# A change to a kernel

A Trainium2 kernel in Tile. Each change is traced through the code before it is run; then its result is given, and at the end why.

## The inputs

From the reference program:

~~~python
D_MODEL = 2048
BATCH = 1
SEQ = 256
DEPTH = 2
N_MIXERS = 2
N_S5_LAYERS = (DEPTH + N_MIXERS - 1) // N_MIXERS
N_ATTN_LAYERS = DEPTH // N_MIXERS
S5_GROUP = 16
S5_GROUPS = D_MODEL // S5_GROUP
S5_STATE = 64
S5_DIRS = 2
S5_DT_MIN = 1e-3
S5_DT_MAX = 1e-1
HEAD_DIM = 64
N_Q_HEADS = D_MODEL // HEAD_DIM
N_KV_HEADS = 4
GQA_GROUP = N_Q_HEADS // N_KV_HEADS
WINDOW = 128
BLOCK = 128
ROPE_THETA = 10000.0
D_FF = 4 * D_MODEL
NORM_EPS = 1e-6
NEG_INF = -1e30
kernel_name = "hybrid_s5_swa_sqrelu_encoder"
~~~

The reference program's inputs, by name, type and shape:

~~~text
x: float32 [1, 256, 2048]
positions: int32 [1, 256]
s5_norm: float32 [1, 2048]
s5_a_re: float32 [1, 2, 128, 64]
s5_a_im: float32 [1, 2, 128, 64]
s5_log_step: float32 [1, 2, 128]
s5_b_re: float32 [1, 2, 128, 64, 16]
s5_b_im: float32 [1, 2, 128, 64, 16]
s5_c_re: float32 [1, 2, 128, 16, 64]
s5_c_im: float32 [1, 2, 128, 16, 64]
s5_d: float32 [1, 2048]
s5_w_glu_a: float32 [1, 2048, 2048]
s5_w_glu_b: float32 [1, 2048, 2048]
attn_norm: float32 [1, 2048]
attn_w_qkv: float32 [1, 2048, 2560]
attn_q_gain: float32 [1, 64]
attn_k_gain: float32 [1, 64]
attn_sink: float32 [1, 32]
attn_w_o: float32 [1, 2048, 2048]
mlp_norm: float32 [2, 2048]
mlp_w_up: float32 [2, 2048, 8192]
mlp_w_down: float32 [2, 8192, 2048]
~~~

## The kernel

This version passes the check below. Parts that the changes do not touch are left out, as marked.

~~~python
import math
from contextlib import ExitStack
import numpy as np
import concourse.bass as bass
import concourse.tile as tile
from concourse import mybir
from concourse.masks import make_identity
F32 = mybir.dt.float32
F32R = mybir.dt.float32r
I32 = mybir.dt.int32
AF = mybir.ActivationFunctionType
ALU = mybir.AluOpType
AX = mybir.AxisListType
P = 128
D = 2048
L = 256
FF = 8192
G = 128
T = 4
NC = L // T
KT = D // P
EPS = 1e-6
KQ = ((0, 1, 2, 3), (0, 1, 2, 3))
NEG = -1e30
HS = ((0, 5, 6, 7, 12, 13, 14, 15, 16), (1, 9, 10, 11, 19, 20, 21, 22, 23))
OT = 0.2
PF, EE, ER = 1, 6, 0.3
SB, SC = 0, 1
EK = {1: 7, 3: 6, 5: 5, 6: 4}
GM, GL, GA, GC = 1, 2, 3, 6
WP = range(9, 33)
QH = ("v", "vv", "vv", "v") + ("vv", "g") * 8
UH = ("vv", "vv", "gggg", "vv", "vv")
OH = ("v",) * 16
class Arena:
    def __init__(self, pool, bounds):
        self.pool, self.live = pool, {}
        self.slots = [[lo, hi, None, None] for lo, hi in zip(bounds, bounds[1:])]
    def get(self, name, shape, dtype=F32, top=False, at=None, lo=0):
        size = -(-int(np.prod(shape)) // 32) * 32
        kind = F32R if dtype == F32R else F32
        fits = []
        for s in self.slots:
            regs = sorted(r for r in self.live.values() if s[0] <= r[0] < s[1])
            if regs and s[2] != kind:
                continue
            end = max(s[0], lo)
            for a, b in regs + [(s[1], s[1])]:
                if at is not None:
                    if end <= at and at + size <= a:
                        fits.append((s, at))
                elif a - end >= size:
                    fits.append((s, a - size if top else end))
                end = max(end, b)
        assert fits and name not in self.live, (name, size, at, self.live)
        s, at = fits[-1 if top else 0]
        if s[2] != kind:
            tag = "slot%d" % s[0]
            s[2], s[3] = kind, self.pool.tile([P, s[1] - s[0]], kind, name=tag, tag=tag)
        self.live[name] = (at, at + size)
        at -= s[0]
        v = s[3][:, at:at + int(np.prod(shape))]
        if dtype != kind:
            v = v.bitcast(dtype)
        if len(shape) > 1:
            ax = "abcdef"[:len(shape)]
            v = v.rearrange("p (%s) -> p %s" % (" ".join(ax), " ".join(ax)), **dict(zip(ax, shape)))
        return v
    def free(self, *names):
        for n in names:
            for k in [k for k in self.live if k == n or k.startswith(n + "#")]:
                del self.live[k]
    def ring(self, name, n, shape, dtype=F32, at=None, lo=0):
        size = -(-int(np.prod(shape)) // 32) * 32
        return Ring([self.get("%s#%d" % (name, i), shape, dtype, at=None if at is None else at + i * size, lo=lo)
                     for i in range(n)])
class Ring:
    def __init__(self, tiles):
        self.tiles, self.i = tiles, -1
    def next(self):
        self.i = (self.i + 1) % len(self.tiles)
        return self.tiles[self.i]
class Scope:
    def __init__(self, ar, name, bufs, lo=0):
        self.ar, self.name, self.bufs, self.rings, self.lo = ar, name, bufs, {}, lo
    def reserve(self, name, n, dtype=F32, bufs=None):
        if name not in self.rings:
            self.rings[name] = self.ar.ring(self.name + "." + name, bufs or self.bufs, [n],
                                            F32R if dtype == F32R else F32, lo=self.lo)
    def tile(self, shape, dtype, name, bufs=None):
        n = int(np.prod(shape[1:]))
        self.reserve(name, n, dtype, bufs)
        t = self.rings[name].next()[:, :n]
        if dtype not in (F32, F32R):
            t = t.bitcast(dtype)
        if len(shape) > 2:
            ax = "abcdef"[:len(shape) - 1]
            t = t.rearrange("p (%s) -> p %s" % (" ".join(ax), " ".join(ax)), **dict(zip(ax, shape[1:])))
        return t
    def close(self):
        for n in self.rings:
            self.ar.free(self.name + "." + n)
def interleave(main, *others):
    others = [[g, r, 0.0] for g, r in others]
    for _ in main:
        for o in list(others):
            o[2] += o[1]
            while o[2] >= 1:
                o[2] -= 1
                if next(o[0], o) is o:
                    others.remove(o)
                    break
    for o in others:
        for _ in o[0]:
            pass
def later(g, n):
    for _ in range(n):
        yield
    yield from g
def steps(g, n):
    for _ in range(n):
        next(g, None)
def early(g, n):
    for _ in range(3 * n):
        yield next(g, None)
def drain(g):
    for _ in g:
        pass
class Kernel:
    def __init__(self, ctx, tc, d):
        self.ctx, self.tc, self.nc, self.d = ctx, tc, tc.nc, d
        nc = tc.nc
        self.const = ctx.enter_context(tc.tile_pool(name="const", bufs=1))
        self.ps = ctx.enter_context(tc.tile_pool(name="ps", bufs=8, space=bass.MemoryType.PSUM))
        self.small = ctx.enter_context(tc.tile_pool(name="small", bufs=2))
        self.ident = self.const.tile([P, P], F32, name="ident")
        make_identity(nc, self.ident)
        self.ones = self.const.tile([P, P], F32, name="ones")
        nc.vector.memset(self.ones, 1.0)
        self.ar = Arena(self.const, [0, 7168, 13312, 15360, 19456, 23552, 31744, 39936, 44032, 48128, 49664, 52224])
    def bank(self):
        return self.ps.tile([P, 512], F32, name="bank")
    def rsqrt_steps(self, y, v, n):
        e = self.nc.vector
        hv = self.small.tile([P, n], F32, name="rs_h")
        t = self.small.tile([P, n], F32, name="rs_t")
        e.tensor_scalar(y.bitcast(I32), v.bitcast(I32), -0.5, 1597463007.0, op0=ALU.mult, op1=ALU.add)
        e.tensor_scalar_mul(hv, v, -0.5)
        for _ in range(3):
            if n == 1:
# ... lines 151 to 157 left out
    def rsqrt(self, y, v, n):
        drain(self.rsqrt_steps(y, v, n))
    def exp_steps(self, out, x, n, pool, r, res=None):
        v = self.nc.vector
        k = pool.tile([P, n], F32, name="ex_k")
        e = pool.tile([P, n], I32, name="ex_e")
        xc = pool.tile([P, n], F32, name="ex_x")
# ... lines 165 to 184 left out
    def sincos_steps(self, s, c, x, n, pool, k=None):
        nc, v = self.nc, self.nc.vector
        k = pool.tile([P, n], F32, name="sc_k") if k is None else k
        r = pool.tile([P, n], F32, name="sc_r")
        h = pool.tile([P, n], F32, name="sc_h")
# ... lines 190 to 211 left out
    def sincos(self, *a):
        drain(self.sincos_steps(*a))
    def cmul(self, e, o, a, b, t):
        e.tensor_mul(t[0], a[0], b[0])
        e.tensor_mul(t[1], a[1], b[1])
        e.tensor_sub(o[0], t[0], t[1])
        e.tensor_mul(t[0], a[0], b[1])
        e.tensor_mul(t[1], a[1], b[0])
        e.tensor_add(o[1], t[0], t[1])
    def s5_setup(self):
        nc, d, ar = self.nc, self.d, self.ar
        v, g, a, pe = nc.vector, nc.gpsimd, nc.scalar, nc.tensor
        prm = ar.get("prm", [3, G], at=45568)
        nc.sync.dma_start(prm, d["prm"])
# ... lines 226 to 241 left out
        rstd = self.small.tile([P, T], F32, name="rstd")
        def norm():
            ss = tp.tile([P, 2, T], F32, name="ss")
            for h in range(2):
                for t in range(T):
                    a.activation(sq[:, :32], xc[:, h, :, t, :], AF.Square, accum_out=ss[:, h, t:t + 1])
                yield
            sps = self.bank()
            for h in range(2):
                pe.matmul(sps[:, :T], lhsT=dd, rhs=ss[:, h], start=(h == 0), stop=(h == 1))
            ms = tp.tile([P, T], F32, name="ms")
            v.tensor_scalar(ms, sps[:, :T], 1.0 / D, EPS, op0=ALU.mult, op1=ALU.add)
            for h in range(2):
                gb = gn[:, h].rearrange("p (g o c) -> p g o c", g=32, o=1).broadcast_to([P, 32, T, 16])
                g.tensor_mul(xc[:, h], xc[:, h], gb)
            self.ms = ms
        def scale(h):
            for t in range(T):
                xb = xc[:, h, :, t, :].rearrange("p g (o c) -> p g o c", o=1).broadcast_to([P, 32, 2, 16])
                o = u2[h].rearrange("p g x (t c) -> p g x t c", t=T)[:, :, :, T - 1 - t, :]
                a.mul(o, xb, rstd[:, t:t + 1])
                yield
        def utrans(h):
            for i in range(0, 32, 4):
                yield
                b = self.bank()
                for j in range(4):
                    pe.transpose(b[:, j * P:(j + 1) * P], u2[h][:, i + j].rearrange("p x c -> p (x c)"), self.ident)
                a.copy(self.u[h][:, i:i + 4].rearrange("p g r c -> p (g r c)"), b)
        def u_scale():
            with self.tc.issue_after(self.evac.ins):
                drain(scale(1))
            ar.free("xc")
        def u_trans(h):
            drain(utrans(h))
            ar.free("u2%d" % h)
        def tables():
            are, aim, lst = prm[:, 0], prm[:, 1], prm[:, 2]
            tb4 = self.bank().rearrange("p (k g) -> p k g", k=4)
            mag, xr, xi, sn, cs = (tp.tile([P, G], F32, name=n) for n in ("mag", "xr", "xi", "sn", "cs"))
            step = tb4[:, 0]
            lam = self.lam = tb.tile([P, 2, 5, G], F32, name="lam")
            t2 = self.t2 = tb.tile([P, 2, 5, G], F32, name="t2")
# ... lines 285 to 294 left out
        def powers():
            lam, t2 = self.lam, self.t2
            for o, x, n in ((2, 1, 1), (3, 1, 2)):
                ov, av = lam[:, :, o:o + n], lam[:, :, x:x + n]
                br, bi = (lam[:, i:i + 1, x + n - 1:x + n].broadcast_to([P, 2, n, G]) for i in range(2))
                tv = t2[:, :, 0:n]
                v.tensor_mul(ov, av, br)
                v.tensor_mul(tv, av, bi)
                v.tensor_sub(ov[:, 0], ov[:, 0], tv[:, 1])
                v.tensor_add(ov[:, 1], ov[:, 1], tv[:, 0])
            H = P // 2
            tab = self.tab
            for lo in (0, H):
                s = slice(lo, lo + H)
                lr = lam[s, 0, 1:T + 1][:, ::-1] if lo else lam[s, 0, 1:T + 1]
                li = lam[s, 1, 1:T + 1][:, ::-1] if lo else lam[s, 1, 1:T + 1]
                a.copy(tab[s, 1], lr)
                v.scalar_tensor_tensor(tab[s, 0], lr, -1.0, li, op0=ALU.mult, op1=ALU.subtract)
                v.tensor_sub(tab[s, 2], li, lr)
            tabp = [self.bank()[:, :n * T * H].rearrange("p (k t g) -> p k t g", k=n, t=T) for n in (2, 1)]
            a.copy(tabp[0], tab[:, :2, :, :H])
            a.copy(tabp[1], tab[:, 2:, :, :H])
            self.tabp = [tabp[0][:, 0], tabp[0][:, 1], tabp[1][:, 0]]
            lb = self.lb = self.bank().rearrange("p (r q g) -> p r q g", r=2, q=2)
            for r, q, i, sg in ((0, 0, 0, 1.0), (0, 1, 1, 1.0), (1, 0, 1, -1.0), (1, 1, 0, 1.0)):
                a.mul(lb[:, r, q], lam[:, i, 4], sg)
# ... lines 321 to 326 left out
        def out_tables():
            H = P // 2
# ... lines 329 to 331 left out
            den, nr = (tp.tile([P, G], F32, name=n) for n in ("step", "mag"))
            f = tb.tile([P, 2, G], F32, name="f")
            g.tensor_mul(t0, are, are)
            g.tensor_mul(t1, aim, aim)
            g.tensor_add(den, t0, t1)
            v.reciprocal(den, den)
            g.tensor_scalar_add(nr, lam[:, 0, 1], -1.0)
            ni = lam[:, 1, 1]
            g.tensor_mul(t0, nr, are)
            g.tensor_mul(t1, ni, aim)
            g.tensor_add(t0, t0, t1)
            g.tensor_mul(f[:, 0], t0, den)
            g.tensor_mul(t0, ni, are)
            g.tensor_mul(t1, nr, aim)
            g.tensor_sub(t0, t0, t1)
            g.tensor_mul(f[:, 1], t0, den)
            yield
            fl = tb.tile([P, 2, T, G], F32, name="fl")
            fb = [f[:, i:i + 1].broadcast_to([P, T, G]) for i in range(2)]
            self.cmul(g, (fl[:, 0], fl[:, 1]), (lam[:, 0, :T], lam[:, 1, :T]), fb, (t2[:, 0, :T], t2[:, 1, :T]))
            yield
# ... lines 353 to 362 left out
    def s5_a(self, h):
        nc, d = self.nc, self.d
        v, g, a, pe = nc.vector, nc.gpsimd, nc.scalar, nc.tensor
        H = P // 2
        e = v if h == 0 else g
        u, tab = self.u[h], self.tab
        def statein(b, pin):
            for i in range(0, 8, 4):
                bk = self.bank()
                for j in range(4):
                    gl = b * 8 + i + j
                    for ri in range(2):
                        for dr in range(2):
                            uu = u[:, gl // 2, gl % 2, :] if dr == 0 else u[:, gl // 2, gl % 2, ::-1]
                            c = (4 * ri + j) * NC
                            pe.matmul(bk[dr * H:(dr + 1) * H, c:c + NC],
                                      lhsT=pin[i // 4][:, j, ri, dr * H:(dr + 1) * H], rhs=uu, start=True, stop=True)
                o = self.states(h, b)[:, :, :, i:i + 4].rearrange("p k r g -> p r g k")
# ... lines 381 to 383 left out
                else:
                    self.evac = a.copy(o, bv)
        prev = None
        for b in range(8):
# ... lines 388 to 393 left out
            for k, src in ((0, bc[:, 1]), (1, bs), (2, bc[:, 0])):
                tb = self.tabp[k][:, :, g0:g0 + 8] if h == 0 else tab[:, k, :, g0:g0 + 8]
                tb = tb.rearrange("p t (g o) -> p g t o", o=1).broadcast_to([P, 8, T, 16])
                sb = src.rearrange("p g (o c) -> p g o c", o=1).broadcast_to([P, 8, T, 16])
                e.tensor_mul(q[:, :, k], tb, sb)
                yield
            pin = [self.r_pin.next(), None]
            for i in range(0, 8, 2):
                if i == 4:
# ... lines 403 to 408 left out
                    pin[1] = self.r_pin.next()
                bk = self.bank()
                for j in range(2):
                    qf = q[:, i + j].rearrange("p k t c -> p (k t c)")
                    for ri in range(2):
                        pe.transpose(bk[:, (2 * j + ri) * P:(2 * j + ri + 1) * P], qf[:, ri * H:ri * H + P], self.ident)
                po = pin[i // 4][:, i % 4:i % 4 + 2].rearrange("p g r c -> p (g r c)")
                if h == 0 and i % 4:
                    v.tensor_copy(po, bk)
                else:
                    self.evac = a.copy(po, bk)
                yield
            prev = (b, pin)
        statein(*prev)
        yield
    def states(self, h, b):
        return self.st[h][:, :, :, b * 8:(b + 1) * 8]
    def s5_scan(self, h):
        v = self.nc.vector
        n, st, t = 64, self.st[h], self.sct
        lb = self.lb[:, :, :, h * n:(h + 1) * n]
        xy = self.bank()[:, :4 * n].rearrange("p (r q g) -> p r q g", r=2, q=2)
        for k in range(1, NC):
            yield v.tensor_mul(xy, lb, st[:, k - 1].rearrange("p r (o g) -> p r o g", o=1).broadcast_to([P, 2, 2, n]))
            yield v.tensor_add(t, xy[:, 0], st[:, k])
            yield v.tensor_add(st[:, k], xy[:, 1], t)
    def s5_expand_steps(self, e, h, b, at):
# ... lines 436 to 439 left out
        E = self.ex[h, b] = self.ar.get("E%d%d" % (h, b), [8, 2 * T, 16], at=at)
        w = self.wt
        for dr in range(2):
            o = E[:, :, T * dr:T * dr + T, :]
            yield
            for k, dst in ((0, o), (1, w)):
                tb = self.ta[:, k, g0:g0 + 8, dr * T:dr * T + T].rearrange("p g (s o) -> p g s o", o=1).broadcast_to([P, 8, T, 16])
                cb = bc[:, k, :, dr, :].rearrange("p g (o c) -> p g o c", o=1).broadcast_to([P, 8, T, 16])
                e.tensor_mul(dst, tb, cb)
            e.tensor_add(o, o, w)
    def s5_expand(self, *a):
        drain(self.s5_expand_steps(*a))
    def s5_kern(self, h, b, at=None):
# ... lines 453 to 456 left out
        E = self.ex[h, b]
        if (h, m) not in self.tp:
            self.tp[h, m] = self.ar.get("tp%d%d" % (h, m), [16, 64], at=at)
        bk = self.bank()
        o = bk.rearrange("p (g t c) -> p g t c", g=8, t=T)
        w = bz[:, :544]
        sk = bz[:, 544:672].rearrange("p (g c) -> p g c", g=8)
        def mm(q, g, t, lhsT, rhs, start=False, stop=False):
            self.km = nc.tensor.matmul(o[q * 32:(q + 1) * 32, g, t], lhsT=lhsT, rhs=rhs, start=start, stop=stop, skip_group_check=True)
# ... lines 466 to 481 left out
        x = b % 2 * 8
        self.kev = nc.scalar.copy(self.tp[h, m][:, x:x + 8].rearrange("p g c -> p (g c)"), bk)
    def s5_shift(self, h, b, eng):
        a = self.nc.scalar
        H = P // 2
        so = self.so[h, b] = self.r_so.next()
        sv = self.states(h, b).rearrange("p k r g -> p g r k")
        for ri, cp in ((0, a.copy), (1, eng)):
            s = slice(ri * H, (ri + 1) * H)
            cp(so[s, :, 0, 1:NC], sv[0:H, :, ri, 0:NC - 1])
            cp(so[s, :, 1, 0:NC - 1], sv[H:P, :, ri, 0:NC - 1][:, :, ::-1])
    def s5_inner(self, h, m):
        H = P // 2
        y = self.ybk[h, m] = self.bank()
        u, tp = self.u[h], self.tp[h, m]
        for x in range(2):
            for j in range(8):
                c = (x * 4 + j // 2) * 64
                self.nc.tensor.matmul(y[j % 2 * H:(j % 2 + 1) * H, c:c + 64], lhsT=u[:, m * 8 + x * 4 + j // 2, j % 2, :], rhs=tp[:, x * 8 + j],
                                      start=(x == 0 and j < 2), stop=False, skip_group_check=True)
        self.ar.free("tp%d%d" % (h, m))
    def s5_out(self, h, b):
        pe = self.nc.tensor
        H = P // 2
        E, so, y = self.ex[h, b], self.so[h, b], self.ybk[h, b // 2]
        for j in range(0, 8, 2):
            c = ((b % 2) * 4 + j // 2) * 64
            for n in range(2):
                for r in range(2):
                    self.om = pe.matmul(y[r * H:(r + 1) * H, c:c + 64], lhsT=so[:, j + r, n, :], rhs=E[:, j + r, n * T:(n + 1) * T, :], start=False,
                              stop=(n == 1), skip_group_check=True)
        self.ar.free("E%d%d" % (h, b))
# ... lines 514 to 517 left out
    def s5_ztrans(self, h, kq):
        z = self.zt[h, kq]
        bk = self.bank()
        for t in range(T):
            self.nc.tensor.transpose(bk[:, t * P:(t + 1) * P], z[:, t], self.ident)
        bv = bk.rearrange("p (t r c) -> p r t c", t=T, r=2)
        o = [self.z[h][:, kq, :, i].rearrange("p r (t c) -> p r t c", t=T) for i in range(2)]
        self.nc.scalar.copy(o[0], bv)
        self.nc.vector.tensor_sub(o[1], bv, o[0].bitcast(F32))
    def wload(self):
        if self.wsrc:
# ... lines 529 to 536 left out
            for i, e in enumerate(how):
                c = slice(i * m, (i + 1) * m)
                self.nc.scalar.copy(hi[:, c], raw[:, c])
                (self.nc.gpsimd if e == "g" else self.nc.vector).tensor_sub(lo[:, c], raw[:, c], hi[:, c].bitcast(F32))
            self.wq.append((hi, lo))
    def wring(self, n):
        ar = self.ar
        ar.free("wraw", "whi", "wlo")
        at = ((9216, 10240), (13312, 14336, 15360), (16384, 17408, 18432)) if n < D else \
            ((19456, 21504), (7168, 9216, 11264), (13312, 15360, 17408))
        self.wr = [Ring([ar.get("%s#%d" % (m, o), [n], dt, at=o) for o in a])
                   for m, dt, a in zip(("wraw", "whi", "wlo"), (F32, F32R, F32R), at)]
    def wnext(self, ahead=1):
        while len(self.wq) < 1 + ahead and self.wsrc and not (self.wq and self.wsrc[0] is None):
            self.wload()
        return self.wq.pop(0)
    def mm3(self, out, xh, xl, wh, wl, first, last):
        pe = self.nc.tensor
        pe.matmul(out, lhsT=xh, rhs=wh, start=first, stop=False)
        pe.matmul(out, lhsT=xl, rhs=wh, start=False, stop=False)
        pe.matmul(out, lhsT=xh, rhs=wl, start=False, stop=last)
    def norm_begin(self, n):
        self.gain_src = self.d["gains"][n]
        self.act = self.ar.get("act", [KT, 2, L], F32R, at=23552)
        self.ss = self.small.tile([P, 2, 4], F32, name="ss")
    def norm_gain(self, cb):
        gain = self.tmp.tile([P, 512], F32, name="gain")
        self.nc.sync.dma_start(gain, self.gain_src[:, cb * 512:(cb + 1) * 512])
        return gain
    def norm_pre(self, cb, tt, gain, hg):
        nc = self.nc
        r = self.resid[:, tt, cb * 512:(cb + 1) * 512]
        nc.gpsimd.tensor_mul(hg, r, gain)
        sq = self.tmp.tile([P, 512], F32, name="sq")
        nc.scalar.activation(sq, r, AF.Square, accum_out=self.ss[:, tt, cb:cb + 1])
    def norm_post(self, cb, tt, hg):
        nc = self.nc
        bk = self.bank()
        for j in range(4):
            nc.tensor.transpose(bk[:, j * P:(j + 1) * P], hg[:, j * P:(j + 1) * P], self.ident)
        o = self.act[:, cb * 4:(cb + 1) * 4, :, tt * P:(tt + 1) * P]
        bv = bk.rearrange("p (k c) -> p k c", k=4)
        self.posted = (nc.scalar.copy(o[:, :, 0], bv), nc.vector.tensor_sub(o[:, :, 1], bv, o[:, :, 0].bitcast(F32)))
    def norm_end(self, tt):
        nc = self.nc
        if tt == 0:
            self.rstd = self.small.tile([P, 2], F32, name="rstd")
        ms = self.small.tile([P, 1], F32, name="ms")
        nc.vector.reduce_sum(ms, self.ss[:, tt, :], axis=AX.X)
        nc.vector.tensor_scalar(ms, ms, 1.0 / D, EPS, op0=ALU.mult, op1=ALU.add)
        self.rsqrt(self.rstd[:, tt:tt + 1], ms, 1)
    def rstd_row(self, rb):
        nc = self.nc
        bk = self.bank()
        for tt in range(2):
            dg = self.small.tile([P, P], F32, name="dg")
            nc.vector.tensor_scalar_mul(dg, self.ident, self.rstd[:, tt:tt + 1])
            nc.tensor.matmul(bk[:, tt * P:(tt + 1) * P], lhsT=self.ones, rhs=dg, start=True, stop=True)
        nc.vector.tensor_copy(rb, bk[:, :L])
    def zk(self, kt):
        return self.z[kt // 8][:, KQ[kt // 8][(kt % 8) // 2], kt % 2]
    def glu_mm(self, bk, kts):
        n = 1
        for i, kt in enumerate(kts):
            if i % n == 0:
                wh, wl = self.wnext()
                n = wh.shape[1] // 1024
                wh, wl = (w.rearrange("p (n x c) -> p n x c", n=n, x=2) for w in (wh, wl))
            for tt in range(2):
                xh, xl = (self.zk(kt)[:, j, tt * P:(tt + 1) * P] for j in range(2))
                for x in range(2):
                    self.mm3(bk[tt][x], xh, xl, wh[:, i % n, x], wl[:, i % n, x], kt == kts[0], kt == kts[-1])
            yield
    def glu_banks(self):
        return [[self.bank() for _ in range(2)] for _ in range(2)]
    def glu_early(self):
        self.part = {}
        for cb in (1, 2, 3, 0):
            bk = self.glu_banks()
            if cb:
                yield from self.glu_mm(bk, range(8))
                gp = self.part[cb] = self.ar.get("gp#%d" % cb, [2, 2, 512], lo=31744)
                for tt in range(2):
                    for x in range(2):
                        self.nc.scalar.copy(gp[:, tt, x], bk[tt][x])
            else:
                self.bk0 = bk
# ... lines 624 to 628 left out
    def glu_post(self, cb, bk):
# ... lines 630 to 633 left out
        for tt in range(2):
# ... lines 635 to 640 left out
            sg = self.tmp.tile([P, 512], F32, name="sq")
            nc.scalar.activation(sg, yb, AF.Sigmoid)
            y = self.tmp.tile([P, 512], F32, name="hg")
# ... lines 644 to 648 left out
        for tt in range(2):
            self.norm_post(cb, tt, hg[tt])
            yield
    def glu_rest(self):
        post = None
        for cb in range(4):
            bk = self.glu_banks() if cb else self.bk0
            mm = self.glu_mm(bk, range(8, KT)) if cb else self.mm0
            if post is None:
                drain(mm)
            else:
                next(mm)
                interleave(mm, (post, 0.7))
            post = self.glu_post(cb, bk)
        return post
    def mlp(self, nxt, fin):
        nc, ar = self.nc, self.ar
        pe = nc.tensor
        last = nxt is None
        pool = Scope(ar, "ml", 2, 48128)
        rb = pool.tile([P, L], F32, name="rb", bufs=1)
        hTs = [ar.get("hT#%d" % i, [n, L], at=o) for i, (n, o) in enumerate(((32, 31744), (16, 39936), (16, 44032)))]
        def hT(kt):
            return hTs[0][:, kt] if kt < 32 else hTs[kt // 16 - 1][:, kt % 16]
        act = self.act
        def up_mm(bk, wh, wl, kts):
            for kt in kts:
                pe.matmul(bk, lhsT=wh[:, kt], rhs=act[:, kt].rearrange("p x c -> p (x c)"), start=(kt == 0), stop=False)
                pe.matmul(bk[:, :L], lhsT=wl[:, kt], rhs=act[:, kt, 0], start=False, stop=(kt == KT - 1))
        def up_post(fb, bk):
            t = pool.tile([P, L], F32, name="up_t")
            nc.scalar.copy(t, bk[:, L:])
            s = pool.tile([P, L], F32, name="up_s")
            nc.vector.tensor_add(s, bk[:, :L], t)
            nc.vector.scalar_tensor_tensor(s, s, 0.0, rb, op0=ALU.max, op1=ALU.mult)
            nc.scalar.activation(hT(fb), s, AF.Square)
        def wup():
            return (w.rearrange("p (k c) -> p k c", k=KT) for w in self.wnext())
# ... lines 687 to 689 left out
        for fb in range(2):
            wh, wl = wup()
            bk = self.bank()
            up_mm(bk, wh, wl, range(12))
            early.append((bk, wh, wl))
            next(fin)
        drain(fin)
        for tt in range(2):
# ... lines 698 to 704 left out
        for fb in range(2, FF // P):
            wh, wl = wup()
            bk = self.bank()
            up_mm(bk, wh, wl, range(KT))
            if post:
                up_post(*post)
            post = (fb, bk)
        NK = FF // P
        def split(kt):
            hh = pool.tile([P, L], F32R, name="hh", bufs=3)
            hl = pool.tile([P, L], F32R, name="hl", bufs=3)
            nc.scalar.copy(hh, hT(kt))
            nc.vector.tensor_sub(hl, hT(kt), hh.bitcast(F32))
            return hh, hl
        def down(kt, tt, hh, hl, wh, wl, cbs=range(4)):
            ts = slice(tt * P, (tt + 1) * P)
            for x, w in ((hh, wh), (hl, wh), (hh, wl)):
                for cb in cbs:
                    pe.matmul(bks[tt][cb], lhsT=x[:, ts], rhs=w[:, cb * 512:(cb + 1) * 512],
                              start=(kt == 0 and w is wh and x is hh), stop=(kt == NK - 1 and w is wl))
        nx = split(0)
        w0 = self.wnext()
        up_post(*post)
        ar.free("act")
        bks = [[self.bank() for _ in range(4)] for _ in range(2)]
        pend = []
        for kt in range(NK):
# ... lines 732 to 745 left out
        ar.free("hT")
        if not last:
            self.norm_begin(nxt)
        def end(tt, cb):
            cs = slice(cb * 512, (cb + 1) * 512)
            gain = None if last else gains[:, cs]
            nc.vector.tensor_add(self.resid[:, tt, cs], self.resid[:, tt, cs], bks[tt][cb])
            if last:
                nc.sync.dma_start(self.d["out"][:, tt, cs], self.resid[:, tt, cs])
            else:
                self.norm_pre(cb, tt, gain, hx[:, tt, cb])
                if cb == 3:
                    self.norm_end(tt)
        def post(tt):
            for cb in range(4):
                self.norm_post(cb, tt, hx[:, tt, cb])
                yield
        for tt in range(2):
            n = 0 if last else len(pend) - 1
            for p in pend[:n]:
                down(p[0], tt, *p[1:])
            for cb in range(4):
                for p in pend[n:]:
                    down(p[0], tt, *p[1:], cbs=(cb,))
                end(tt, cb)
        pool.close()
        if not last:
            drain(post(0))
            return post(1)
    def attn(self, fin):
        pool = Scope(self.ar, "at", 2, 39936)
        fin = self.attn_(pool, fin)
        pool.close()
        self.ar.free("aT")
        return fin
    def attn_setup(self, pool):
        nc, d, v = self.nc, self.d, self.nc.vector
        pos = pool.tile([P, 2], I32, name="pos", bufs=1)
        fr = pool.tile([P, 32], F32, name="fr", bufs=1)
        gq = pool.tile([P, 2, 64], F32, name="gq", bufs=1)
        self.bias = pool.tile([P, 2, L], F32, name="bias", bufs=1)
        self.sink = pool.tile([P, 32], F32, name="sink", bufs=1)
        for t, n in ((pos, "pos"), (fr, "freq"), (gq, "qkg"), (self.bias, "band"), (self.sink, "sink")):
            nc.gpsimd.dma_start(t, d[n])
        pf = pool.tile([P, 2], F32, name="pf", bufs=1)
        v.tensor_copy(pf, pos)
        self.ropeA = pool.tile([P, 2, 2, 64], F32, name="ropeA", bufs=1)
        self.ropeB = pool.tile([P, 2, 2, 64], F32, name="ropeB", bufs=1)
        ang = pool.tile([P, 2, 32], F32, name="ang", bufs=1)
        sn = pool.tile([P, 64], F32, name="sn", bufs=1)
        cs = pool.tile([P, 64], F32, name="cs", bufs=1)
        for tt in range(2):
            v.tensor_scalar_mul(ang[:, tt], fr, pf[:, tt:tt + 1])
        self.sincos(sn, cs, ang.rearrange("p t f -> p (t f)"), 64, pool)
        for x in range(2):
            for tt in range(2):
                s, c = sn[:, tt * 32:(tt + 1) * 32], cs[:, tt * 32:(tt + 1) * 32]
                v.tensor_mul(self.ropeA[:, x, tt, :32], c, gq[:, x, :32])
                v.tensor_mul(self.ropeA[:, x, tt, 32:], c, gq[:, x, 32:])
                v.scalar_tensor_tensor(self.ropeB[:, x, tt, :32], s, -1.0, gq[:, x, 32:], op0=ALU.mult, op1=ALU.mult)
                v.tensor_mul(self.ropeB[:, x, tt, 32:], s, gq[:, x, :32])
    def rope(self, pool, src, n, x, tt):
        v = self.nc.vector
        t1 = pool.tile([P, n, 2, 32], F32, name="rp_a") if n == 8 else self.tmp.tile([P, n, 2, 32], F32, name="gain")
        t2 = pool.tile([P, n, 2, 32], F32, name="rp_b", bufs=1) if n == 8 else self.tmp.tile([P, n, 2, 32], F32, name="sq")
        sv = src.rearrange("p (n s c) -> p n s c", n=n, s=2)
        A = self.ropeA[:, x, tt].rearrange("p (o s c) -> p o s c", o=1, s=2).broadcast_to([P, n, 2, 32])
        B = self.ropeB[:, x, tt].rearrange("p (o s c) -> p o s c", o=1, s=2).broadcast_to([P, n, 2, 32])
        v.tensor_mul(t1, sv, A)
        v.tensor_mul(t2, sv[:, :, ::-1], B)
        self.nc.gpsimd.tensor_add(t1, t1, t2)
        return t1.rearrange("p n s c -> p (n s c)")
    def head_r(self, pool, src, n, tt, scale, name):
        nc, v = self.nc, self.nc.vector
        sq = self.tmp.tile([P, 512], F32, name="sq")
        nc.scalar.activation(sq[:, :n * 64], src, AF.Square, scale=self.rstd[:, tt:tt + 1])
        ms = self.small.tile([P, n], F32, name="hms")
        v.reduce_sum(ms, sq[:, :n * 64].rearrange("p (n c) -> p n c", n=n), axis=AX.X)
        v.tensor_scalar(ms, ms, 1.0 / 64, EPS, op0=ALU.mult, op1=ALU.add)
        r = pool.tile([P, n], F32, name=name)
        self.rsqrt(r, ms, n)
        v.tensor_scalar(r, r, self.rstd[:, tt:tt + 1], scale, op0=ALU.mult, op1=ALU.mult)
        return r
    def attn_head(self, pool, g, banks):
        nc, v, a, pe = self.nc, self.nc.vector, self.nc.scalar, self.nc.tensor
        kT, vt = self.kT, self.vt
        def stages(tt):
            s = {}
            def rot():
                s["r"] = self.head_r(pool, banks[tt], 8, tt, 0.125, "r8")
                s["q"] = self.rope(pool, banks[tt], 8, 0, tt)
            def turn():
                bk = self.bank()
                for j in range(4):
                    pe.transpose(bk[:, j * P:(j + 1) * P], s["q"][:, j * P:(j + 1) * P], self.ident)
                s["qT"] = pool.tile([P, 4, P], F32, name="qT")
                a.copy(s["qT"].rearrange("p h c -> p (h c)"), bk)
                s["sm"] = pool.tile([P, 8, L], F32, name="sm")
                s["mx"] = self.small.tile([P, 8], F32, name="mx")
            def scores(hq):
                bks = [self.bank() for _ in range(2)]
                for i in range(2):
                    for j in range(2):
                        c = slice(j * 64, (j + 1) * 64)
                        pe.matmul(bks[j][:, i * L:(i + 1) * L], lhsT=s["qT"][c, 2 * hq + i], rhs=kT[c, g], start=True, stop=True)
                for i in range(2):
                    for j in range(2):
                        h = 2 * (2 * hq + i) + j
                        v.tensor_tensor_reduce(out=s["sm"][:, h], in0=bks[j][:, i * L:(i + 1) * L], in1=self.bias[:, tt],
                                               scale=1.0, scalar=-3.0e38, op0=ALU.add, op1=ALU.max, accum_out=s["mx"][:, h:h + 1])
            def soft():
                mx, sm = s["mx"], s["sm"]
                snk = self.sink[:, g * 8:(g + 1) * 8]
                nm = self.small.tile([P, 8], F32, name="nm")
                es = self.small.tile([P, 8], F32, name="es")
                den = self.small.tile([P, 8], F32, name="den")
                v.tensor_mul(mx, mx, s["r"])
                v.tensor_max(mx, mx, snk)
                v.tensor_scalar_mul(nm, mx, -1.0)
                v.tensor_add(es, snk, nm)
                a.activation(es, es, AF.Exp)
                for h in range(8):
                    a.activation(sm[:, h], sm[:, h], AF.Exp, scale=s["r"][:, h:h + 1], bias=nm[:, h:h + 1], accum_out=den[:, h:h + 1])
                v.tensor_add(den, den, es)
                v.reciprocal(den, den)
                for h in range(8):
                    v.tensor_scalar_mul(sm[:, h], sm[:, h], den[:, h:h + 1])
            def flip(hp):
                bk = self.bank()
                for j in range(2):
                    for kt in range(2):
                        pe.transpose(bk[:, (2 * j + kt) * P:(2 * j + kt + 1) * P], s["sm"][:, 2 * hp + j, kt * P:(kt + 1) * P], self.ident)
                pT = s["pT", hp] = pool.tile([P, 2, 2, P], F32, name="pT")
                a.copy(pT.rearrange("p a b c -> p (a b c)"), bk)
            def mix(hp):
                if hp == 0:
                    s["ob"] = self.bank()
                for j in range(2):
                    for kt in range(2):
                        pe.matmul(s["ob"][j * 64:(j + 1) * 64, hp * P:(hp + 1) * P], lhsT=vt[:, kt, g * 64:(g + 1) * 64],
                                  rhs=s["pT", hp][:, j, kt], start=(kt == 0), stop=(kt == 1))
                if hp == 3:
                    o = self.aT[:, g * 4:(g + 1) * 4, :, tt * P:(tt + 1) * P]
                    ov = s["ob"].rearrange("p (h c) -> p h c", h=4)
                    a.copy(o[:, :, 0], ov)
                    v.tensor_sub(o[:, :, 1], ov, o[:, :, 0].bitcast(F32))
            return [rot, turn, lambda: scores(0), lambda: (scores(1), soft()),
                    lambda: (flip(0), flip(1)), lambda: (mix(0), flip(2)), lambda: (mix(1), flip(3)), lambda: mix(2), lambda: mix(3)]
        return stages(0), stages(1)
    def proj(self, x, bk, kts, k0, kn):
        for kg in kts:
            wh, wl = (w.rearrange("p (k c) -> p k c", k=4) for w in self.wnext())
            for k in range(4):
                self.proj_tile(x, bk, kg, wh, wl, (0, 1), k0, kn, (k,))
                yield
    def proj_tile(self, x, bk, kg, wh, wl, tts, k0, kn, ks=range(4)):
        for k in ks:
            kt = kg * 4 + k
            for tt in tts:
                xh, xl = (x[:, kt, i, tt * P:(tt + 1) * P] for i in range(2))
                self.mm3(bk[tt], xh, xl, wh[:, k], wl[:, k], kt == k0, kt == kn)
    def attn_(self, pool, fin):
        nc, v, a, pe = self.nc, self.nc.vector, self.nc.scalar, self.nc.tensor
        pool.reserve("sm", 8 * L)
        self.attn_setup(pool)
        self.kT = pool.tile([P, 4, L], F32, name="kT", bufs=1)
        self.vt = pool.tile([P, 2, L], F32, name="vt", bufs=1)
        bk = [self.bank() for _ in range(2)]
        kw = []
        posted = self.posted
        for kg in range(3):
            with self.tc.issue_after(posted[0].ins), self.tc.issue_after(posted[1].ins):
                wh, wl = (w.rearrange("p (k c) -> p k c", k=4) for w in self.wnext(1 if kg < 2 else 0))
            kw.append((wh, wl))
            self.proj_tile(self.act, bk, kg, wh, wl, (0,), 0, KT - 1)
            if kg < 2:
                next(fin)
                next(fin)
        drain(fin)
        self.ar.free("hx", "hg")
        self.aT = self.ar.get("aT", [KT, 2, L], F32R, at=31744)
        for kg in range(3):
            self.proj_tile(self.act, bk, kg, *kw[kg], (1,), 0, KT - 1)
            if kg == 0:
                self.wload()
        drain(self.proj(self.act, bk, (3,), 0, KT - 1))
        kr = []
        for tt in range(2):
            kb = bk[tt][:, :L]
            r = self.head_r(pool, kb, 4, tt, 1.0, "rk")
            kn = self.tmp.tile([P, 4, 64], F32, name="hg")
            v.tensor_mul(kn, kb.rearrange("p (n c) -> p n c", n=4), r.rearrange("p (n o) -> p n o", o=1).broadcast_to([P, 4, 64]))
            a.mul(self.vt[:, tt], bk[tt][:, L:], self.rstd[:, tt:tt + 1])
            k4 = self.rope(pool, kn.rearrange("p n c -> p (n c)"), 4, 1, tt)
            kd = pool.tile([P, 4, 2, 64], F32, name="pT")
            for i in range(2):
                nc.gpsimd.tensor_copy(kd[:, :, i], k4.rearrange("p (n c) -> p n c", n=4))
            kr.append(kd)
        def keys(tt):
            b = self.bank()
            for j in range(4):
                pe.transpose(b[:, j * P:(j + 1) * P], kr[tt][:, j].rearrange("p a c -> p (a c)"), self.ident)
            a.copy(self.kT[:, :, tt * P:(tt + 1) * P], b.rearrange("p (g c) -> p g c", g=4))
        ob = {}
        def mains():
            for g in range(4):
                bk = [self.bank() for _ in range(2)]
                yield from self.proj(self.act, bk, range(4), 0, KT - 1)
                st[g] = self.attn_head(pool, g, bk)
            for cb in range(2):
                ob[cb] = [self.bank() for _ in range(2)]
            for cb in range(2):
                yield from self.proj(self.aT, ob[cb], range(3), 0, KT - 1)
        st = {}
        for i, _ in enumerate(mains()):
            if i in (1, 2):
                keys(i - 1)
            for tt in range(2):
                for k, at in enumerate(HS[tt]):
                    g, r = divmod(i - 16 - at, 16)
                    if r == 0 and 0 <= g < 4:
                        st[g][tt][k]()
        self.ar.free("act")
        self.norm_begin(2)
        def fin(cb):
            gain = self.norm_gain(cb)
            hg = []
            for tt in range(2):
                cs = slice(cb * 512, (cb + 1) * 512)
                v.tensor_add(self.resid[:, tt, cs], self.resid[:, tt, cs], ob[cb][tt])
                hg.append(self.tmp.tile([P, 512], F32, name="hg"))
                self.norm_pre(cb, tt, gain, hg[tt])
                yield
            for tt in range(2):
                self.norm_post(cb, tt, hg[tt])
                yield
        def fins(*cbs):
            for cb in cbs:
                yield from fin(cb)
        for cb in range(2):
            drain(self.proj(self.aT, ob[cb], (3,), 0, KT - 1))
        for cb in range(2, 4):
            ob[cb] = [self.bank() for _ in range(2)]
            interleave(self.proj(self.aT, ob[cb], range(4), 0, KT - 1), (fins(0, 1) if cb == 2 else fins(2), 0.15))
        return fins(3)
    def run(self):
        nc, d, ar = self.nc, self.d, self.ar
        self.wq = []
        self.whow = {**{163 - j: h for j, h in enumerate(QH)}, **{143 - j: h for j, h in enumerate(OH)}, **{291 - j: h for j, h in enumerate(UH)}}
        self.wsrc = ([d["wge"][c, k] for c in (1, 2, 3, 0) for k in range(KT // 2)] + [None] + [d["wgl"][c, k] for c in range(4) for k in range(KT // 4)]
                     + [d["wup"][0, b] for b in range(64)] + [d["wdn"][0, b] for b in range(64)]
                     + [d["wqkv"][c, k] for c in range(5) for k in range(4)]
                     + [d["wo"][c, k] for c in range(2) for k in range(3)] + [d["wo"][c, 3] for c in range(2)]
                     + [d["wo"][c, k] for c in range(2, 4) for k in range(4)]
                     + [d["wup"][1, b] for b in range(64)] + [d["wdn"][1, b] for b in range(64)])
        v, g = nc.vector, nc.gpsimd
        out_tables, u_scale, tmps = self.s5_setup()
        self.ex, self.tp, self.so, self.zt, self.ybk = {}, {}, {}, {}, {}
        self.r_q = ar.ring("q", 2, [8, 3, T, 16], at=4096)
        self.r_pin = ar.ring("pin", 3, [4, 2, P], at=7168)
        self.r_bca = ar.ring("bca", 2, [2, 8, 16], at=11264)
        self.r_bs = ar.ring("bs", 2, [8, 16], at=11776)
        self.r_bc = Ring([ar.get("bc#%d" % at, [2, 8, 2, 16], at=at) for at in (51712, 12032)])
        self.sct = ar.get("y", [2, 64], at=48192)
        self.wt = ar.get("wt", [8, T, 16], at=48320)
        self.st = []
        interleave(self.s5_a(0), (out_tables(), OT))
        u_scale()
        for t in tmps:
            t.close()
        ar.free("prm")
        self.r_bz = Ring([ar.get("bz#%d" % at, [672], at=at) for at in (12544, 48832, 45568, 46240, 46912)])
        order = range(8)
# ... lines 1019 to 1021 left out
        def expand(h, *bs):
            for b in bs:
                yield from self.s5_expand_steps(g, h, b, (at1 if h else at0)[b])
        q = [self.s5_scan(0)]
        def ekern(h, *bs):
            for b in bs:
                yield from expand(h, b)
                self.s5_kern(h, b, att[h][b // 2])
                if b in (1, 3):
                    self.s5_inner(0, b // 2)
                yield
# ... lines 1033 to 1042 left out
        def sc(n):
            steps(q[1], 3 * n)
# ... lines 1045 to 1080 left out
        def glu(n, m=GM):
            for _ in range(n):
                next(ge, None)
                sc(m)
# ... lines 1085 to 1117 left out
DD = np.ascontiguousarray(np.tile(np.eye(H2, dtype=np.float32), (2, 2)))
IREP = np.concatenate([np.zeros((P, 16), np.float32), np.tile(np.eye(16, dtype=np.float32), (8, 1)), np.zeros((P, 16), np.float32)], axis=1)
GPERM = (np.arange(2)[:, None, None] * 64 + np.arange(2)[None, None, :] * 32 + np.arange(32)[None, :, None]).reshape(-1)
def lay_s5(x, s5_norm, s5_a_re, s5_a_im, s5_log_step, s5_b_re, s5_b_im, s5_c_re, s5_c_im, s5_d, **_):
    c = np.ascontiguousarray
    def gp(t):
        return t[:, GPERM].transpose(0, 2, 1).reshape(P, G)
    lst = np.broadcast_to(s5_log_step[0][:, :, None], (2, G, H2))
    prm = np.stack([gp(s5_a_re[0]), gp(s5_a_im[0]), gp(lst)], axis=1)
    B = [t[0][:, GPERM] for t in (s5_b_re, s5_b_im)]
    C = [t[0][:, GPERM] for t in (s5_c_re, s5_c_im)]
# ... lines 1129 to 1143 left out
def lay_dense(x, positions, s5_w_glu_a, s5_w_glu_b, attn_norm, attn_w_qkv, attn_q_gain, attn_k_gain,
# ... lines 1145 to 1148 left out
    r["pos"] = c(positions[0][TOK].reshape(2, P).T)
    r["freq"] = c(np.broadcast_to(FREQ, (P, 32)))
    r["qkg"] = c(np.broadcast_to(np.stack([attn_q_gain[0], attn_k_gain[0]]), (P, 2, 64)))
    r["band"] = BAND
    r["sink"] = c(np.broadcast_to(attn_sink[0], (P, 32)))
    r["gains"] = c(np.broadcast_to(np.stack([mlp_norm[0], attn_norm[0], mlp_norm[1]])[:, None], (3, P, D)))
    def blocks(w, k):
        w = w.reshape(KT // k, k, P, -1, 512).transpose(3, 0, 2, 1, 4)
        return w
# ... lines 1158 to 1168 left out
TOK = 4 * (np.arange(L) % NC) + np.arange(L) // NC
FREQ = (np.float32(10000.0) ** (-np.arange(32, dtype=np.float32) * np.float32(2.0) / np.float32(64))).astype(np.float32)
BAND = np.ascontiguousarray(
    np.where(np.abs(TOK[:, None] - TOK[None, :]) <= 128, 0.0, NEG).astype(np.float32).reshape(2, P, L).transpose(1, 0, 2))
def kernel(**inputs):
# ... lines 1174 to 1178 left out
    d = {k: nc.dram_tensor("in_" + k, t.shape, mybir.dt.from_np(t.dtype), kind="ExternalInput").ap()
         for k, t in arrays.items()}
    d["out"] = nc.dram_tensor("out", (P, 2, D), F32, kind="ExternalOutput").ap()
# ... lines 1182 to 1189 left out
~~~

## The check

Each version is built for the chip and then run in the instruction-level simulator with its race detector on. The run must end, and the outputs must be finite and agree with the reference within bounds. A version can fail by a data race, a semaphore race, a deadlock, NaN or inf, wrong values, a read of memory that it has not written, or a refusal by the build. The simulator fills memory that was never written with NaN and refuses most reads of bytes that still belong to an earlier tile. Tile gives a tile its slot at its first write; tiles of one tag take their slots in the order in which the code first writes them, while other ready work may be reordered; a deadlock over slots is found when the kernel is built.

## Change 1, to the kernel above

~~~diff
--- before.py
+++ after.py
@@ -22,7 +22,7 @@
 EPS = 1e-6
 KQ = ((0, 1, 2, 3), (0, 1, 2, 3))
 NEG = -1e30
-HS = ((0, 5, 6, 7, 12, 13, 14, 15, 16), (1, 9, 10, 11, 19, 20, 21, 22, 23))
+HS = ((0, 5, 6, 7, 11, 12, 13, 14, 15, 17), (1, 9, 10, 11, 18, 19, 20, 21, 22, 24))
 OT = 0.2
 PF, EE, ER = 1, 6, 0.3
 SB, SC = 0, 1
@@ -868,8 +868,7 @@
                     a.activation(sm[:, h], sm[:, h], AF.Exp, scale=s["r"][:, h:h + 1], bias=nm[:, h:h + 1], accum_out=den[:, h:h + 1])
                 v.tensor_add(den, den, es)
                 v.reciprocal(den, den)
-                for h in range(8):
-                    v.tensor_scalar_mul(sm[:, h], sm[:, h], den[:, h:h + 1])
+                s["den"] = den
             def flip(hp):
                 bk = self.bank()
                 for j in range(2):
@@ -881,16 +880,24 @@
                 if hp == 0:
                     s["ob"] = self.bank()
                 for j in range(2):
+                    h = 2 * hp + j
                     for kt in range(2):
-                        pe.matmul(s["ob"][j * 64:(j + 1) * 64, hp * P:(hp + 1) * P], lhsT=vt[:, kt, g * 64:(g + 1) * 64],
-                                  rhs=s["pT", hp][:, j, kt], start=(kt == 0), stop=(kt == 1))
+                        pe.matmul(s["ob"][:, h * 64:(h + 1) * 64], lhsT=s["pT", hp][:, j, kt], rhs=vt[:, kt, g * 64:(g + 1) * 64],
+                                  start=(kt == 0), stop=(kt == 1))
                 if hp == 3:
-                    o = self.aT[:, g * 4:(g + 1) * 4, :, tt * P:(tt + 1) * P]
-                    ov = s["ob"].rearrange("p (h c) -> p h c", h=4)
-                    a.copy(o[:, :, 0], ov)
-                    v.tensor_sub(o[:, :, 1], ov, o[:, :, 0].bitcast(F32))
+                    s["o"] = pool.tile([P, 8, 64], F32, name="o")
+                    v.tensor_mul(s["o"], s["ob"].rearrange("p (h c) -> p h c", h=8),
+                                 s["den"].rearrange("p (h o) -> p h o", o=1).broadcast_to([P, 8, 64]))
+            def back():
+                bk = self.bank()
+                for j in range(4):
+                    pe.transpose(bk[:, j * P:(j + 1) * P], s["o"][:, 2 * j:2 * j + 2].rearrange("p h c -> p (h c)"), self.ident)
+                o = self.aT[:, g * 4:(g + 1) * 4, :, tt * P:(tt + 1) * P]
+                ov = bk.rearrange("p (h c) -> p h c", h=4)
+                a.copy(o[:, :, 0], ov)
+                v.tensor_sub(o[:, :, 1], ov, o[:, :, 0].bitcast(F32))
             return [rot, turn, lambda: scores(0), lambda: (scores(1), soft()),
-                    lambda: (flip(0), flip(1)), lambda: (mix(0), flip(2)), lambda: (mix(1), flip(3)), lambda: mix(2), lambda: mix(3)]
+                    lambda: (flip(0), flip(1)), lambda: (mix(0), flip(2)), lambda: (mix(1), flip(3)), lambda: mix(2), lambda: mix(3), back]
         return stages(0), stages(1)
     def proj(self, x, bk, kts, k0, kn):
         for kg in kts:
~~~

### Trace

1. The diff in order.
- `HS` grows from 9 to 10 offsets per token half. The last offset goes 16 → 17 for tt=0 and 23 → 24 for tt=1, and several middle ones move one earlier.
- `soft()` drops eight in-place scalings of `sm` and keeps `s["den"]` (pool `small`, tag `den`, 2 buffers).
- `mix` swaps operands: out `ob[:, h*64:(h+1)*64]`, lhsT `pT[:, j, kt]` [128,128], rhs `vt` [128,64].
- `mix(3)` now writes the new arena ring `o`, [P,8,64], two copies of 512 words, by a VectorE multiply with `den`.
- New `back` takes one PSUM bank, does four transposes and writes `aT[:, g*4:(g+1)*4, :, tt*P:(tt+1)*P]`. The stage list gains `back`.

2. Mixing algebra. Is the output layout still right? `pT` holds keys on partitions and queries in the free dimension. The product is queries × 64, and `den` is per query and head, so the late division is exact in algebra. `back` transposes heads 2j and 2j+1 into partitions 0–63 and 64–127 of k-tile g*4+j. The old code put head 2*hp+j at partitions `j*64` of k-tile g*4+hp. The layouts are identical. Values close here.

3. Legality and PSUM. Each 64-column group in `ob` runs start then stop before the next group starts. The Trainium skill's PSUM page says `first_mm` clears written-bits, not data, across the bank and quadrants. An already finished group keeps its data, and no later matmul adds to it. The VectorE multiply has one PSUM input (`ob`), one SBUF input (`den`) and an SBUF output, all fp32: legal. Transposes read SBUF `o` and write a full 512-column bank.

4. `den` lifetime. Relative to group 0, `soft` runs at 7 (tt0), 11 (tt1), 23 and 27 for the next group. The reads in `mix(3)` come at 15, 22, 31, 38. The third allocation, at 23, replaces the one read at 15; the fourth, at 27, replaces the one read at 22. Two buffers are enough.

5. Rings. `pT`: flips 0 and 1 at 11, then mix0/flip2 at 12, mix1/flip3 at 13, mix2 at 14, mix3 at 15. tt1 uses 18 to 22, and the next group starts at 27. Slots go a, b, a, b with each read before its overwrite. `sm`: written at 6 and 7, last flipped at 13; tt1 at 10 and 11, last flipped at 20; the next group's tt0 scores begin at 22. `o`: written at 15 and 22, read at 17 and 24. All close in program order.

6. Arena space for `o`. Does the scope `at`, from 39936, still fit? `sm` fills 39936..44032. Slot 44032 (4096 words) gets pos 32, fr 32, gq 128, bias 512, sink 32, pf 32, ropeA and ropeB 512, ang/sn/cs 192, and the three visible sincos rings 384: 1856. Then kT 1024, vt 512, rk 64, one pT 512: 3968. The second pT goes to slot 48128. r8 64 brings the first slot to 4032. Slot 48128 (1536): pT 512 + rp_a 1024 = 1536, full. Slot 49664 (2560): rp_b 512, qT 1024, o 1024 = 2560, full exactly. In words this fits with no room in the last slot. Lines of `sincos_steps` are left out, so another ring there cannot be excluded; the printed lines give a fit.

7. Banks. `back` holds one bank briefly at 17 or 24, and `ob` is now released by the multiply at 15 or 22. At i=64 and later, output banks take four of eight, with tt1's `ob` plus transient flip or transpose banks. No cycle is visible.

8. The schedule of `back` against its consumers. Stages fire where `divmod(i - 16 - at, 16)` gives remainder 0, so group g, offset at fires at i = 16 + at + 16g. `mains()` yields 16 times for each of four groups: i = 0..63. `st[g]` is set before i = 16(g+1), so first stages are safe. Then `proj(self.aT, ob[cb], range(3), ...)` yields 12 times for each of two cb: i = 64..75 and 76..87.

9. Group 0, tt1: `back` fires at i=40. Group 1: i=56. Both precede i=64, where k-tile 0 is read. For tt0, group 2 fires at 65 and group 3 at 81, before their uses.

10. Group 2, tt1: i = 16+24+32 = 72. Who reads k-tile 8 first? For cb=0, i=64..67 reads k-tiles 0..3, i=68..71 reads 4..7, and i=72 reads k-tile 8. `proj` does `self.proj_tile(x, bk, kg, wh, wl, (0, 1), k0, kn, (k,))` and then `yield`, so the matmul for kt=8 is written before the loop body at i=72 calls `st[g][tt][k]()`. It reads `x[:, 8, i, 128:256]` with nothing written there in `aT`. Formerly offset 23 wrote it at i=71, one step early. The dependency tracker orders this read before the later write; it cannot supply the data.

11. Group 3, tt1: i = 16+24+48 = 88. The last index from `mains()` is 87, so this `back` is never called. The old offset 23 landed exactly on 87. Later `drain(self.proj(self.aT, ob[cb], (3,), 0, KT - 1))` reads k-tiles 12..15 with tt=1, never written at all.

12. What do those bytes hold? `aT` is 16·2·256 = 8192 words at 31744, the whole slot 31744..39936. `self.ar.get("aT", [KT, 2, L], F32R, at=31744)` asks for kind F32R. The printed `hT` use of that slot is F32, and `if s[2] != kind` then makes a fresh tile under the same tag. The left-out `mlp` lines hold `hx`, but `hx` feeds gpsimd multiplies and fp32 transposes like `hg`, so F32 fits there too. The unwritten part of `aT` is therefore memory belonging to an earlier tile, a refused read rather than merely stale finite numbers.

13. Weighing. The arithmetic and ring lifetimes hold, and the exact space fit leaves a small risk of build refusal from unseen lines. Two faults are certain in program order: the k-tile 8 read at i=72 ahead of its write, and the missing final `back`. The first is met earlier. The forecast is a refused read of unwritten `aT` bytes; wrong values would follow only if the arena tile were unchanged.

Verdict before the run: it reads memory that it has not written, or goes out of bounds (chance of passing: 3 in 100).

### Result

The version read memory that it had not written, or went out of bounds.

~~~text
RuntimeError: Attempt to read data for sbuf tensor slot31744_9283 (id: 49) accessed memory that's potentially conflicting with
  - slot31744_302 (line 59, 
~~~

## Trying a fix

Steps 10 to 12 found it: slot31744_9283 (id 49) is the tile behind `aT`, refused over bytes of slot31744_302, to which line 59 belongs; the message is cut there. The last offset of tt=1 must be at most 23, and `mix(3)` at 22 leaves 23 free.

~~~diff
--- before.py
+++ after.py
@@ -23,5 +23,5 @@
 KQ = ((0, 1, 2, 3), (0, 1, 2, 3))
 NEG = -1e30
-HS = ((0, 5, 6, 7, 11, 12, 13, 14, 15, 17), (1, 9, 10, 11, 18, 19, 20, 21, 22, 24))
+HS = ((0, 5, 6, 7, 11, 12, 13, 14, 15, 17), (1, 9, 10, 11, 18, 19, 20, 21, 22, 23))
 OT = 0.2
 PF, EE, ER = 1, 6, 0.3
~~~

With offset 23, `back` for tt=1 runs at i = 39, 55, 71 and 87: group 2 before k-tile 8 is read at 72, and group 3 inside the 88 steps. `o` is written at 22 and read at 23, and no ring grows. The build already accepted the arena layout. At 23 one `back` bank joins two score banks and two projection banks, within eight. The remaining risk is a hidden fault in the new mixing matmuls or their values. Chance of passing: 91 in 100.

The patched version passed the check.

The run confirms one changed offset, and nothing of the change is given up; the patched version was not run on a chip. The patch cures the fault, since both late `back` calls now precede their readers. The forecast's "two score banks and two projection banks" does not hold at i = 87: no scores run there, and `ob[0]` and `ob[1]` hold four banks beside the one of `back`, still within eight.

## Why change 1 failed

The rule is that a write to `aT` has to be issued before its reader, and inside the range of `mains()`. It comes from the loop code: what stands before a `yield` is issued ahead of the stages of that index. Before the change the last offset, 23 with `mix(3)`, met it exactly, at 71 and 87. Which k-tile the refused read belonged to is only likely: k-tile 8.

A chip would be harmed too: the code never computes the last head group's second token half into `aT`, so the projection would use old bytes (not run).

The trace in hindsight. The forecast was right. Steps 10 and 11 decided it, and both hold. Step 6 could not see the rest of `sincos_steps`, and step 12 leaned on left-out lines for `hx`; the message confirms that the slot had an earlier owner. Step 12 is wrong that `hx` feeds gpsimd multiplies: in `norm_pre` it is their output, and it feeds only the transposes. Step 7 is wrong that the output banks take four of eight from i = 64: `ob[1]` is first written at 76, so until then only the two of `ob[0]` are held. The failing run had already passed the build, and the patched version keeps the `o` ring, the late `den` division and the extra bank. That settles the doubts of steps 6 and 7 on space and banks.

To carry over. When a stage is added to a schedule driven by a loop index, compute the firing index of the last group's last stage against the loop's final index. Also compare each group's writing stage with the index at which its data is first read, counting code before the `yield` as earlier.
